# A change to a kernel

A Trainium2 kernel in raw Bass. Each change is traced through the code before it is run; then its result is given, and at the end why.

## The inputs

From the reference program:

~~~python
D_MODEL = 1024
BATCH = 1
SEQ = 512
DEPTH = 2
CHUNK = 64
N_HEADS_DN = 8
HEAD_DIM_DN = 128
KEY_WIDTH = N_HEADS_DN * HEAD_DIM_DN
SHORT_CONV = 4
CONV_CH = D_MODEL
DW_WIDTH = 31
D_FF = 2816
IN_COLS = 4 * KEY_WIDTH + 2 * N_HEADS_DN + 2 * CONV_CH + 2 * D_MODEL
EPS = 1e-6
kernel_name = 'hybrid_gdn_conformer_macaron_trunk'
_drawn_inputs = setup_inputs
def setup_inputs(seed: int = 0) -> dict:
    key = jax.random.key(seed)
    ks = jax.random.split(key, 24)
    def nrm(k, shape, scale):
        return jax.random.normal(k, shape, jnp.float32) * scale
    def gain(k, shape):
        return 1.0 + 0.02 * jax.random.normal(k, shape, jnp.float32)
    dt = jnp.exp(jax.random.uniform(ks[9], (DEPTH, N_HEADS_DN), jnp.float32,
                                    minval=float(np.log(1e-3)), maxval=float(np.log(1e-1))))
    return {
        'x': nrm(ks[0], (BATCH, SEQ, D_MODEL), 1.0),
        'ffn1_norm': gain(ks[1], (DEPTH, D_MODEL)),
        'ffn1_w_gate': nrm(ks[2], (DEPTH, D_MODEL, D_FF), D_MODEL ** -0.5),
        'ffn1_w_up': nrm(ks[3], (DEPTH, D_MODEL, D_FF), D_MODEL ** -0.5),
        'ffn1_w_down': nrm(ks[4], (DEPTH, D_FF, D_MODEL), D_FF ** -0.5),
        'mix_norm': gain(ks[5], (DEPTH, D_MODEL)),
        'w_in': nrm(ks[6], (DEPTH, D_MODEL, IN_COLS), D_MODEL ** -0.5),
        'qkv_conv_w': nrm(ks[7], (DEPTH, SHORT_CONV, 3 * KEY_WIDTH), SHORT_CONV ** -0.5),
        'a_log': jnp.log(jax.random.uniform(ks[8], (DEPTH, N_HEADS_DN), jnp.float32,
                                            minval=1.0, maxval=16.0)),
        'dt_bias': dt + jnp.log(-jnp.expm1(-dt)),
        'head_norm': gain(ks[10], (DEPTH, HEAD_DIM_DN)),
        'w_a_out': nrm(ks[11], (DEPTH, KEY_WIDTH, D_MODEL), KEY_WIDTH ** -0.5),
        'dw_conv_w': nrm(ks[12], (DEPTH, DW_WIDTH, CONV_CH), DW_WIDTH ** -0.5),
        'dw_conv_b': nrm(ks[13], (DEPTH, CONV_CH), 0.02),
        'conv_norm': gain(ks[14], (DEPTH, CONV_CH)),
        'w_b_out': nrm(ks[15], (DEPTH, CONV_CH, D_MODEL), CONV_CH ** -0.5),
        'w_o': nrm(ks[16], (DEPTH, D_MODEL, D_MODEL), D_MODEL ** -0.5),
        'ffn2_norm': gain(ks[17], (DEPTH, D_MODEL)),
        'ffn2_w_gate': nrm(ks[18], (DEPTH, D_MODEL, D_FF), D_MODEL ** -0.5),
        'ffn2_w_up': nrm(ks[19], (DEPTH, D_MODEL, D_FF), D_MODEL ** -0.5),
        'ffn2_w_down': nrm(ks[20], (DEPTH, D_FF, D_MODEL), D_FF ** -0.5),
        'final_norm': gain(ks[21], (D_MODEL,)),
    }
def setup_inputs(seed=0):
    import zlib
    import numpy as np
    out = dict(_drawn_inputs(seed))
    spreads = {}
    factors = {'ffn1_norm': 4.189,
     'mix_norm': 3.152,
     'head_norm': 24.451,
     'dw_conv_b': 11.435,
     'conv_norm': 36.358,
     'ffn2_norm': 15.62,
     'final_norm': 20.375}
    for name, (base, spread) in spreads.items():
        noise = np.random.default_rng([zlib.crc32(name.encode()), seed]).standard_normal(out[name].shape)
        drawn = base * np.exp(spread * noise) if base else spread * noise
        out[name] = __import__('jax').numpy.asarray(drawn.astype(out[name].dtype))
    for name, factor in factors.items():
        out[name] = (out[name] * factor).astype(out[name].dtype)
    return out
~~~

## The kernel

This version passes the check below. Parts that the changes do not touch are left out, as marked.

~~~python
from contextlib import ExitStack
import numpy as np
import concourse.bass as bass
from concourse import mybir
from concourse.alu_op_type import AluOpType as ALU
P = 128
DEPTH, SEQ, D, FF, HEADS = 2, 512, 1024, 2816, 8
KT = D // P
FT = FF // P
NC = SEQ // P
TAPS, SC = 31, 4
EPS = 1e-6
SLOTS = 4
UNIT = KT * P
# ... lines 15 to 17 left out
R_F1, R_D1, R_H, R_T, R_O, R_F2, R_D2, R_LAYER = 0, 11, 17, 29, 37, 39, 50, 56
V_F1, V_D1, V_T, V_O, V_F2, V_D2, V_LAYER = 0, 11, 17, 23, 25, 36, 42
G_LAYER = 14
PRE = 3
C_Q, C_K, C_V, C_G, C_AB, C_VAL, C_GT, C_GA, C_GB = 0, D, 2 * D, 3 * D, 4 * D, 4 * D + 16, 5 * D + 16, 6 * D + 16, 7 * D + 16
# ... lines 23 to 30 stand in the diff
    r, c = np.arange(P)[:, None], np.arange(P)[None, :]
# ... lines 32 to 39 stand in the diff
        self.sem, self.names, self.at, self.n = sem, names, {x: i + 1 for i, x in enumerate(names)}, 0
        assert len(self.at) == len(names)
    def step(self, name):
        assert self.names[self.n % len(self.names)] == name, (name, self.names[self.n % len(self.names)])
        self.n += 1
# ... lines 45 to 54 stand in the diff
LATE = 5
assert PE_ORDER.count("H") == 6 * HALVES, PE_ORDER.count("H")
# ... lines 57 to 72 stand in the diff
          dt_bias, head_norm, w_a_out, dw_conv_w, dw_conv_b, conv_norm, w_b_out, w_o, ffn2_norm,
          ffn2_w_gate, ffn2_w_up, ffn2_w_down, final_norm, consts, out):
    ds = bass.ds
    with ExitStack() as ctx:
        place = [(nc.sbuf_base + 63) // 64 * 64]
        def sb(name, shape, dt=F32):
            t = nc.alloc_sbuf_tensor_at(name, [P, *shape], dt, offset=place[0])
            place[0] += (4 * int(np.prod(shape)) + 63) // 64 * 64
            return t
        cst = sb("cst", [N_CONST, P])
        ident = cst[:, I_ID, :]
# ... lines 84 to 89 left out
        raw = [sb(f"raw{s}", [UNIT]) for s in range(SLOTS)]
        w_hi = [sb(f"w_hi{s}", [UNIT], F32R) for s in range(SLOTS)]
        w_lo = [sb(f"w_lo{s}", [UNIT], F32R) for s in range(SLOTS)]
# ... lines 93 to 96 left out
        sqb = [sb(f"sqb{i}", [SEQ]) for i in range(2)]
        nrm = sb("nrm", [4, NC])
        pw = sb("pw", [2, NC])
        hf = [sb(f"hf{i}", [SEQ]) for i in range(2)]
# ... lines 101 to 106 stand in the diff
        act_hi = sb("act_hi", [FT, SEQ], F32R)
        act_lo = sb("act_lo", [FT, SEQ], F32R)
        sg_f, a_f = hf, sqb
        ffn_end = place[0]
# ... lines 111 to 122 left out
        qa, ka, va = (sb(n, [SEQ]) for n in ("qa", "ka", "va"))
# ... lines 124 to 127 left out
        (qT, kT, dec, thv, attn, qd, NT, X, XT, Y) = (
            sb(n, [SEQ]) for n in "qT kT dec thv attn qd NT X XT Y".split())
        valb, gth, sgn, sgc, og = hf[0], hf[1], sqb[0], sqb[1], ssq
        S, R, VN = (sb(n, [P]) for n in ("S", "R", "VN"))
        hsc = sb("hsc", [HEADS, HS_N, NC])
        hs = sb("hs", [HS_N, NC])
        sm = sb("sm", [7, NC])
        ksum = sb("ksum", [NC])
# ... lines 136 to 147 left out
        kd = sb("kd", [SEQ])
        vs = sb("vs", [SEQ])
# ... lines 150 to 163 left out
        bank = [ctx.enter_context(nc.psum_tensor(f"bank{i}", [P, SEQ], F32)) for i in range(8)]
# ... lines 165 to 173 left out
        neg_done = sem("neg_done")
# ... lines 175 to 217 left out
        xy_seen = sem("xy_seen")
# ... lines 219 to 233 left out
        pe_dn = Steps(sem("pe_dn"), PE_STEPS)
        ve_dn = Steps(sem("ve_dn"), DVE_STEPS)
        ac_dn = Steps(sem("ac_dn"), ACT_STEPS)
        po_dn = Steps(sem("po_dn"), POOL_STEPS)
        pe_tl = Steps(sem("pe_tl"), PE_TAIL)
        ve_tl = Steps(sem("ve_tl"), DVE_TAIL)
        ac_tl = Steps(sem("ac_tl"), ["osq"])
        po_tl = Steps(sem("po_tl"), ["sum", "rs"])
        ac_ds = Steps(sem("ac_ds"), ACT_DENSE)
        ve_ds = Steps(sem("ve_ds"), DVE_DENSE)
        ve_sg = Steps(sem("ve_sg"), ["sg"])
        ve_cr = Steps(sem("ve_cr"), ["craw"])
        block = ctx.enter_context(nc.Block())
        X_TILES = 8 + 24 * DEPTH
        def chunked(t):
            return t[:, :].rearrange("p (c i) -> p c i", c=NC)
        def each_chunk(i):
# ... lines 251 to 256 stand in the diff
        def _(sp):
            sp.dma_start(cst[:, 0:1, :], consts[:, 0:1, :]).then_inc(ident_in, 16)
            for k in range(NC):
                sp.dma_start(raw[k][:, :], x[0, k * P:(k + 1) * P, :]).then_inc(x_in[k], 16)
            w_in_v = w_in.rearrange("l (k p) c -> l p k c", p=P)
            def unit(Rd, own, mine, c, src, kts=KT):
                if mine is not None:
                    if mine is lo_g:
                        sp.wait_ge(lo_g[c % SLOTS], (own + c // SLOTS) * 16)
# ... lines 266 to 268 left out
                sp.dma_start(dst, src).then_inc(raw_landed[c % SLOTS], 16)
# ... lines 270 to 283 left out
            sp.dma_start(cst[:, 1:, :], consts[:, 1:, :]).then_inc(const_in, 16)
# ... lines 285 to 338 left out
        def _(pe):
            def mm(o, a, b, start=True, stop=True, **kw):
                return nc.tensor.matmul(o, a, b, start=start, stop=stop, **kw)
# ... lines 342 to 404 left out
            for l in range(DEPTH):
# ... lines 406 to 435 left out
                            pe.wait_ge(ve_sg.sem, ve_sg.after(rd, "sg"))
# ... lines 437 to 447 left out
                def each(o, a, b, name):
                    for c in range(NC):
                        m = mm(o[:, c * P:c * P + P], a[:, c * P:c * P + P], b[:, c * P:c * P + P])
                    m.then_inc(*pe_dn.step(name))
                def turn(o, a, name):
                    for c in range(NC):
                        m = nc.tensor.transpose(o[:, c * P:c * P + P], a[:, c * P:c * P + P], ident)
                    m.then_inc(*pe_dn.step(name))
                def stage(name, rn):
                    def ve(n, r=rn):
                        pe.wait_ge(ve_dn.sem, ve_dn.after(r, n))
                    def ac(n, r=rn):
                        pe.wait_ge(ac_dn.sem, ac_dn.after(r, n))
                    if name == "gr":
# ... lines 462 to 464 left out
                        m.then_inc(*pe_dn.step(name))
                    elif name == "kt":
                        ve("kT")
                        turn(bank[1], kT, name)
                    elif name == "kk":
                        each(bank[2], kT, kT, name)
                    elif name == "kq":
                        ve("qT")
                        each(bank[3], kT, qT, name)
                    elif name == "vt":
                        ve("vT")
                        pe.wait_ge(ve_tl.sem, ve_tl.after(rn - 1, "og"))
                        turn(bank[4], va, name)
# ... lines 478 to 504 stand in the diff
                        t = slice(c * P, c * P + P)
                        ve(f"vn{c}")
                        pe.wait_ge(po_dn.sem, po_dn.after(rn, "qd"))
                        if c:
                            mm(bank[4][:, t], S[:, :], qd[:, t], stop=False)
                        m = mm(bank[4][:, t], VN[:, :], attn[:, t], start=(c == 0))
                        if c < NC - 1:
                            m = mm(bank[2][:, 0:P], kd[:, t], VN[:, :])
                        m.then_inc(*pe_dn.step(name))
                    elif name[0] == "p":
                        c = int(name[1:])
                        ve(f"s{c - 1}")
                        mm(bank[0][:, 0:P], kT[:, c * P:c * P + P], S[:, :]).then_inc(*pe_dn.step(name))
                def tail(name, rn):
                    if name == "so":
                        pe.wait_ge(po_tl.sem, po_tl.after(rn, "sum"))
                        pe.wait_ge(ve_tl.sem, ve_tl.after(rn - 1, "oF"))
                        for c in range(NC):
                            m = mm(bank[5][:, c:c + 1], attn[:, c * P:c * P + P], ones[:, 0:1])
                    else:
                        pe.wait_ge(po_tl.sem, po_tl.after(rn, "rs"))
                        for c in range(NC):
# ... lines 527 to 537 stand in the diff
                    else:
                        stage(name, rn)
                def head(dense, rn, before=True):
                    s = 0
                    for name in PE_ORDER:
                        if name == "H":
                            dense_half(s, *dense)
                            s += 1
                            if rn is None:
                                if s == HALVES:
                                    norm_stats(l * 3 + 1, 2)
                                elif s == HALVES + HALVES // 2:
                                    norm_spread(l * 4 + 1, 3)
                                elif s == 2 * HALVES:
                                    ab_columns()
                                elif s == 3 * HALVES:
                                    ab_turn()
                        elif rn is None:
                            continue
                        elif name in PE_TAIL:
                            if before:
                                tail(name, rn - 1)
                        else:
                            run_stage(name, rn)
# ... lines 562 to 606 left out
                with pe.Fori(0, N) as i:
                    for c in range(4):
                        pe.wait_ge(lo_v, l * (V_LAYER * 4) + i * 4 + ((V_T + 1) * 4 + c + 1 + SLOTS))
# ... lines 610 to 618 left out
                with pe.Fori(0, 2) as i:
                    for j in range(4):
                        pe.wait_ge(lo_v, l * (V_LAYER * 4) + i * 4 + (V_O * 4 + j + 1 + SLOTS))
# ... lines 622 to 629 left out
            for c in range(NC):
                for half in range(2):
# ... lines 632 to 634 left out
                    for k in range(4):
                        m = nc.tensor.transpose(bank[n % 2][:, k * P:k * P + P], xT[:, 4 * half + k, c * P:c * P + P], ident)
                    m.then_inc(fin_t, 1)
        @block.scalar
        def _(act):
            def hi(Rd, c, residue=False):
                act.wait_ge(raw_landed[c % SLOTS], Rd * 16 + 16 * (c // SLOTS + 1))
# ... lines 642 to 648 stand in the diff
                    act.wait_ge(ssq_done, rn * 7 + (m - 2))
                dst = ssq if m == 0 else sqb[m % 2]
                nc.scalar.activation(dst[:, :], xT[:, m, :], ACT.Square).then_inc(sq_done, 1)
            def norm_hi(l, ks):
                for k in ks:
                    act.wait_ge(hf_done, l * 8 + (k + 1))
                    nc.scalar.activation(g_hi[:, k, :], hb[k % 4][:, :], ACT.Copy).then_inc(ghi_done, 1)
            def x_hi(k, row):
                nc.scalar.activation(h_hi[:, k, :], xT[:, k, :], ACT.Copy, scale=pcol[:, k, row:row + 1]).then_inc(hhi_done, 1)
            def ffn(l, w, r_f, r_d, nrm_i, upd0):
                end = w == 1 and l == DEPTH - 1
                with act.Fori(0, FT // 2) as i:
                    Rd = l * R_LAYER + i + r_f
# ... lines 662 to 690 left out
            for l in range(DEPTH):
# ... lines 692 to 694 left out
                def ab_first():
                    act.wait_ge(ab_v, l * AB_V + 4)
                    nc.scalar.activation(abw[:, 1, :, :], abw[:, 1, :, :], ACT.Exp, scale=-1.0).then_inc(ab_a, 1)
                    nc.scalar.activation(abw[:, 5, :, :].rearrange("p h c -> p c h"), ab[:, :, 8:16], ACT.Tanh, scale=0.5).then_inc(ab_a, 1)
                    nc.scalar.activation(alb[:, 0, :], alb[:, 0, :], ACT.Exp).then_inc(ab_a, 1)
# ... lines 700 to 705 left out
                def dense_steps(t, Rd, c0, rd):
                    if rd == l * 8:
                        act.wait_ge(scaled, l * 6 + t + 1)
                    else:
                        act.wait_ge(used, Rd * 4 + (c0 + t + 1 + SLOTS))
                    if rd == l * 8 and t == 3:
                        act.wait_ge(hlo_g, l * 4 + 4)
                        act.wait_ge(hlo_v, l * 4 + 4)
                    bk = bank[6 + t % 2]
                    if rd is None:
                        if t == 0:
                            act.wait_ge(ve_dn.sem, ve_dn.after(l * 8 + 7, "vT"))
                            act.wait_ge(pe_dn.sem, pe_dn.after(l * 8 + 7, "vt"))
                        m = t // 2 + PRE * (t % 2)
                        nc.scalar.activation(mg[:, m, :], bk[:, :], ACT.Tanh, scale=0.5).then_inc(gate_done, 1)
                    elif t < 3:
                        n, dst, acc = (("q", q_raw, qa), ("k", k_raw, ka), ("v", v_raw, va))[t]
                        act.wait_ge(ve_ds.sem, ve_ds.after(rd - 1, f"{n}3"))
                        nc.scalar.activation(dst[:, SC - 1:], bk[:, :], ACT.Copy).then_inc(*ac_ds.step(f"{n}_raw"))
                        act.wait_ge(ve_dn.sem, ve_dn.after(rd - 1, f"{n}T"))
                        if n == "v":
                            act.wait_ge(pe_dn.sem, pe_dn.after(rd - 1, "vt"))
                        act.wait_ge(ve_ds.sem, ve_ds.after(rd, "dcol"))
                        w = PR_QKV + 3 * (SC - 1) + t
                        nc.scalar.activation(acc[:, :], bk[:, :], ACT.Copy, scale=dcol[:, w:w + 1]).then_inc(*ac_ds.step(f"{n}_tap"))
                    elif t == 3:
                        act.wait_ge(ve_cr.sem, ve_cr.after(rd - 1, "craw"))
                        nc.scalar.activation(gth[:, :], bk[:, :], ACT.Tanh, scale=0.5).then_inc(*ac_ds.step("g_th"))
                    elif t == 4:
                        act.wait_ge(ve_cr.sem, ve_cr.after(rd - 1, "craw"))
                        nc.scalar.activation(valb[:, :], bk[:, :], ACT.Copy).then_inc(*ac_ds.step("val"))
                    else:
                        act.wait_ge(ve_sg.sem, ve_sg.after(rd, "sg"))
                        nc.scalar.activation(gth[:, :], bk[:, :], ACT.Tanh, scale=0.5).then_inc(*ac_ds.step("gt_th"))
                def c_square(m, last=False):
                    act.wait_ge(taps, l * (8 * TAPS) + (m + 2) * TAPS)
                    if m >= 3:
# ... lines 743 to 748 stand in the diff
                    def ve(n, r=rn):
# ... lines 750 to 824 stand in the diff
                    for half in range(2):
                        head((Rh + p * 3 + 3, 6 * half, l * 8 + p * 2 + (2 + half)), l * 8 + p * 2 + (1 + half))
                Rt = l * R_LAYER + R_T
                head((Rt, 0, None), l * 8 + 7)
                def c_tanh(k):
# ... lines 830 to 832 left out
                    nc.scalar.activation(cth[k % 2][:, :], hb[k % 4][:, :], ACT.Tanh).then_inc(cth_done, 1)
                c_tanh(0)
                for k in range(KT):
# ... lines 836 to 838 left out
                    nc.scalar.activation(c_hi[:, k, :], hb[k % 4][:, :], ACT.Copy).then_inc(chi_done, 1)
# ... lines 840 to 844 left out
                def mg_round(k):
                    act.wait_ge(mg_done, l * 8 + (k + 2))
                    nc.scalar.activation(mg_hi[:, k, :], mg[:, k, :], ACT.Copy).then_inc(mghi_done, 1)
                def gates(m, last=False):
                    Rd = l * R_LAYER + m + (R_T + 3)
                    for c in range(4):
                        if last and c == 3:
                            act.wait_ge(used, Rd * 4 + (2 + 1 + SLOTS))
                            for k in range(KT - 1):
                                mg_round(k)
                        if c < 2:
                            act.wait_ge(used, Rd * 4 + (c + 1 + SLOTS))
                            act.wait_ge(clo_g, l * 4 + 4)
                            act.wait_ge(ta_done, l * (2 * N) + m * 2 + (c + 1))
                            nc.scalar.activation((thA, thB)[c][:, :], bank[c][:, :], ACT.Tanh, scale=0.5).then_inc(th_done, 1)
# ... lines 860 to 871 left out
        def _(dve):
            tt, ts, stt = nc.vector.tensor_tensor, nc.vector.tensor_scalar, nc.vector.scalar_tensor_tensor
# ... lines 874 to 906 left out
            def ffn(l, w, r_f, v_f, r_d, v_d, nrm_i, nf, row):
# ... lines 908 to 911 left out
                with dve.Fori(0, FT // 2) as i:
                    Rd, Vd = l * R_LAYER + i + r_f, l * V_LAYER + i + v_f
# ... lines 914 to 956 left out
            for l in range(DEPTH):
# ... lines 958 to 970 left out
                def scale(t):
# ... lines 972 to 979 left out
                    dve.wait_ge(ve_ds.sem, ve_ds.after(rd - 1, "v3"))
# ... lines 981 to 994 left out
                    dve.wait_ge(ac_dn.sem, ac_dn.after(rd - 1, "sgc"))
# ... lines 996 to 1054 left out
                def head(dense, hn, rn, before=True):
# ... lines 1056 to 1082 left out
                    def ac(n, r=rn):
                        dve.wait_ge(ac_dn.sem, ac_dn.after(r, n))
                    def pe_(n, r=rn):
                        dve.wait_ge(pe_dn.sem, pe_dn.after(r, n))
                    def po_(n, r=rn):
                        dve.wait_ge(po_dn.sem, po_dn.after(r, n))
                    def me(n, r=rn):
                        dve.wait_ge(ve_dn.sem, ve_dn.after(r, n))
                    def conv(t, j):
                        if not dense:
                            fill()
                            return
                        conv_tap(dense[0], t, j)
                    def silu_gate():
                        if not dense:
                            fill()
                            return
                        gate_product(dense[0])
# ... lines 1101 to 1107 stand in the diff
                                fill()
                            elif x in DVE_TAIL:
                                tail(x, rn - 1, hn - 1)
                            elif x == "g":
                                silu_gate()
                            elif x == "l":
                                late_tap()
                            elif x == "c":
                                conv_input()
                            else:
# ... lines 1118 to 1127 stand in the diff
                        dve.wait_ge(ab_v, (l + 1) * AB_V)
                        ts(hs[:, :, :], hsc[:, hn, :, :], 1.0, None, ALU.mult).then_inc(*ve_dn.step("hs"))
                        def act_of(n, src, dst, th):
                            ac(f"th{n}")
                            stt(out=dst[:, :], in0=th[:, :], scalar=1.0, in1=src[:, :], op0=ALU.add, op1=ALU.mult).then_inc(*ve_dn.step(f"{n}T"))
                        act_of("k", ka, kT, Y)
                        late_tap()
                        pe_("gr")
                        for c in range(NC):
                            a = ts(dec[:, c * P:c * P + P], bank[0][:, c * P:c * P + P], hs[:, HS_GC, c:c + 1], 0.0, ALU.subtract, ALU.min)
                        a.then_inc(*ve_dn.step("dmin"))
# ... lines 1139 to 1142 left out
                        ts(sm[:, 0, :], ksum[:, :], EPS, None, ALU.add).then_inc(*ve_dn.step("skE"))
                        me("skE")
                        nc.vector.reciprocal(sm[:, 1, :], sm[:, 0, :]).then_inc(*ve_dn.step("rden"))
                        me("rden")
                        tt(sm[:, 2, :], sm[:, 1, :], hs[:, HS_BETA, :], ALU.mult).then_inc(*ve_dn.step("bnk2"))
                        me("bnk2")
                        ts(sm[:, 6, :], sm[:, 2, :], -1.0, None, ALU.mult).then_inc(*ve_dn.step("neg"))
# ... lines 1150 to 1155 left out
                        a.then_inc(*ve_dn.step("NT"))
                        me("NT")
                        ac("XTI")
                        dve.sem_inc(xy_seen, 1)
                        nc.vector.copy_predicated(chunked(XT), where(I_M1T), chunked(NT)).then_inc(*ve_dn.step("x2T"))
# ... lines 1161 to 1198 left out
                        dve.wait_ge(ac_tl.sem, ac_tl.after(rn, "osq"))
                        a = stt(out=og[:, :], in0=bank[4][:, :], scalar=hnh[:, 0:1], in1=sgc[:, :], op0=ALU.mult, op1=ALU.mult)
                    elif name == "vE":
                        dve.wait_ge(pe_tl.sem, pe_tl.after(rn, "so"))
                        a = ts(sm[:, 4, :], bank[5][:, 0:NC], P * EPS * EPS, None, ALU.add)
                    elif name == "oF":
                        dve.wait_ge(pe_tl.sem, pe_tl.after(rn, "fb"))
# ... lines 1206 to 1272 left out
                def gates(m, last=False):
                    Rd = l * R_LAYER + m + (R_T + 3)
# ... lines 1275 to 1310 left out
        def _(pool):
            tt = nc.gpsimd.tensor_tensor
# ... lines 1313 to 1321 left out
            def sum_squares(done, sums, n, base, ms=None):
                for m in ms or range(1, n + 1):
# ... lines 1324 to 1326 left out
                    tt(ssq[:, :], ssq[:, :], sqb[m % 2][:, :], ALU.add).then_inc(sums, 1)
            def inverse_root(nf):
                pool.wait_ge(var_done, nf + 1)
                tt(nrm[:, 1, :], nrm[:, 0, :], pw[:, 0, :], ALU.pow).then_inc(rs_done, 1)
            def h_rest(l, k):
                pool.wait_ge(ghi_done, l * 8 + (k + 1))
                tt(g_lo[:, k, :], hb[k % 4][:, :], g_hi[:, k, :].bitcast(F32), ALU.subtract).then_inc(hlo_g, 1)
            pool.wait_ge(init, 4)
            for m in range(1, KT):
# ... lines 1336 to 1338 left out
                tt(ssq[:, :], ssq[:, :], x_sq[:, m, :], ALU.add).then_inc(ssq_done, 1)
            for l in range(DEPTH):
                inverse_root(l * 4)
                Rh = l * R_LAYER + R_H
# ... lines 1343 to 1347 left out
                lo(Rh, l * G_LAYER, SLOTS - 1)
                def c_sum(m):
# ... lines 1350 to 1352 left out
                    tt(csum[:, :], csum[:, :], csq[m % 2][:, :], ALU.add).then_inc(csq_done, 1)
                def head(Rd, G, c0, rn, before=True, gates=False):
                    def ac(n):
                        pool.wait_ge(ac_dn.sem, ac_dn.after(rn, n))
# ... lines 1357 to 1374 stand in the diff
                            h_rest(l, 4 * t + 2)
                        lo(Rd, G, c0 + t + 4)
                        if gates:
                            for m in ((1,), (2, 3), (4, 5), (6,))[t]:
                                c_sum(m)
                def square_sum(rn):
                    pool.wait_ge(ac_dn.sem, ac_dn.after(rn, "qsq"))
                    pool.wait_ge(ac_tl.sem, ac_tl.after(rn, "osq"))
                    tt(attn[:, :], attn[:, :], NT[:, :], ALU.add).then_inc(*po_tl.step("sum"))
                def mean_root(rn):
                    pool.wait_ge(ve_tl.sem, ve_tl.after(rn, "vE"))
                    tt(sm[:, 5, :], sm[:, 4, :], pw[:, 0, :], ALU.pow).then_inc(*po_tl.step("rs"))
# ... lines 1387 to 1401 left out
                for k in range(0, KT, 2):
                    pool.wait_ge(chi_done, l * 8 + (k + 1))
                    tt(c_lo[:, k, :], hb[k % 4][:, :], c_hi[:, k, :].bitcast(F32), ALU.subtract).then_inc(clo_g, 1)
                for k in range(0, KT, 2):
                    pool.wait_ge(mghi_done, l * 8 + (k + 1))
                    tt(mg_lo[:, k, :], mg[:, k, :], mg_hi[:, k, :].bitcast(F32), ALU.subtract).then_inc(mglo_g, 1)
# ... lines 1408 to 1414 left out
def kernel(**inputs):
# ... lines 1416 to 1419 left out
    for name in _INS + ["consts"]:
        a = constants() if name == "consts" else np.ascontiguousarray(inputs[name])
        arrays[f"in_{name}"] = a
        args.append(nc.dram_tensor(f"in_{name}", a.shape, mybir.dt.from_np(a.dtype), kind="ExternalInput").ap())
# ... lines 1424 to 1426 left out
~~~

## The check

Each version is built for the chip and then run in the instruction-level simulator with its race detector on. The run must end, and the outputs must be finite and agree with the reference within bounds. A version can fail by a data race, a semaphore race, a deadlock, NaN or inf, wrong values, a read of memory that it has not written, or a refusal by the build. The simulator fills memory that was never written with NaN and refuses most reads of bytes that still belong to an earlier tile.

## Change 1, to the kernel above

~~~diff
--- before.py
+++ after.py
@@ -23,8 +23,7 @@
 PR_DW, PR_B, PR_CN, PR_F1, PR_MIX, PR_F2, PR_QKV, PR_N = 0, 31, 32, 33, 34, 35, 36, 48
 I_ID, I_INCL, I_M1T, I_LV = 0, 1, 2, 3
 LEVELS = 6
-I_LASTT = I_LV + LEVELS
-N_CONST = I_LASTT + 1
+N_CONST = I_LV + LEVELS
 AB_V, AB_G = 15, 13
 HS_G, HS_GC, HS_NEG, HS_BETA, HS_KD, HS_GL, HS_N = 0, 1, 2, 3, 4, 5, 6
 def constants():
@@ -32,8 +31,7 @@
     mats = [r == c, r <= c, (r % 2 == 0) & (c == r + 1)]
     for lv in range(LEVELS):
         s = 2 << lv
-        mats.append(((r // s) % 2 == 1) & (c // s == r // s - 1))
-    mats.append(mats[-1].T)
+        mats.append(r // s == c // s)
     return np.ascontiguousarray(np.stack(mats, 1).astype(np.float32))
 class Steps:
     def __init__(self, sem, names):
@@ -45,10 +43,10 @@
         return self.sem, 1
     def after(self, rnd, name):
         return (rnd + 1) * len(self.names) + self.at[name]
-PE_ORDER = "H H gr H H kt kk H kq H so H H x2t vt H H y0 fb H H xy0".split()
+PE_ORDER = "H H gr H H kt kk H kq H so H H x2t vt H H xt0 y0 fb H H xy0".split()
 for _l in range(1, LEVELS):
-    PE_ORDER += f"H H H H xt{_l - 1} y{_l} H H H xy{_l}".split()
-PE_ORDER += "H H vn0 H H os0".split()
+    PE_ORDER += ("H H H " if _l < LEVELS - 1 else "H H H H ").split() + f"xt{_l} y{_l} H H H xy{_l}".split()
+PE_ORDER += "H H H xtf H H H vn0 H H os0".split()
 for _c in range(1, NC):
     PE_ORDER += f"H H p{_c} H H vn{_c} H H H os{_c}".split()
 HALVES = 12
@@ -57,16 +55,16 @@
 PE_STEPS = [x for x in PE_ORDER if x not in ("H", "so", "fb")]
 PE_TAIL = ["so", "fb"]
 DVE_STEPS = ["hs", "kT", "dmin", "qT", "skE", "rden", "bnk2", "neg", "NT", "x2T", "vT", "attnT"]
-DVE_STEPS += [f"x{_l}" for _l in range(LEVELS)]
+DVE_STEPS += [f"yd{_l}" for _l in range(LEVELS)]
 DVE_STEPS += ["vn0", "s0"]
 for _c in range(1, NC):
     DVE_STEPS += [f"r{_c}", f"vn{_c}"] + ([f"s{_c}"] if _c < NC - 1 else [])
 DVE_TAIL = ["og", "vE", "oF", "ohi", "olo"]
-ACT_STEPS = ["thk", "thq", "XTI", "thv", "ksq", "decT", "eg", "kd", "sgc", "X2", "Y0", "vs"]
-for _l in range(1, LEVELS):
-    ACT_STEPS += [f"XT{_l - 1}", f"Y{_l}"]
-ACT_STEPS += ["qsq"]
-POOL_STEPS = ["rk", "deci", "qd"]
+ACT_STEPS = ["thk", "thq", "XTI", "thv", "ksq", "decT", "eg", "kd", "sgc"]
+for _l in range(LEVELS):
+    ACT_STEPS += [f"XO{_l}", f"XE{_l}", f"XT{_l}"]
+ACT_STEPS += ["vs", "XF", "XTF", "qsq"]
+POOL_STEPS = ["rk", "deci", "n0", "n1", "qd"] + [f"n{_l}" for _l in range(2, LEVELS)]
 ACT_DENSE = ["q_raw", "q_tap", "k_raw", "k_tap", "v_raw", "v_tap", "g_th", "val", "gt_th"]
 DVE_DENSE = ["dcol", "q1", "q2", "q3", "k1", "k2", "k3", "v1", "v2", "v3"]
 def trunk(nc, x, ffn1_norm, ffn1_w_gate, ffn1_w_up, ffn1_w_down, mix_norm, w_in, qkv_conv_w, a_log,
@@ -101,6 +99,7 @@
         hnw = sb("hnw", [1])
         hnh = sb("hnh", [1])
         hb = [*hf, *sqb]
+        YD = sb("YD", [2 * P])
         arena = place[0]
         x_sq = sb("x_sq", [KT, SEQ])
         place[0] = arena
@@ -251,6 +250,11 @@
             return cst[:, i:i + 1, :].broadcast_to([P, NC, P])
         def where(i):
             return each_chunk(i).bitcast(mybir.dt.int32)
+        def alternate(t, lv, odd):
+            return t[:, :].rearrange("p (b t s) -> p b t s", t=2, s=2 << lv)[:, :, odd, :]
+        def packed(t, at, lv):
+            return t[:, at * 2 * P:at * 2 * P + 2 * P].rearrange("p (b s) -> p b s", s=2 << lv)
+        NO = [(t, i) for t in (Y, dec, thv) for i in range(2)]
         def whole(col):
             return col.broadcast_to([P, P])
         @block.sync
@@ -478,27 +482,36 @@
                     elif name == "x2t":
                         ve("x2T")
                         ac("eg")
-                        turn(bank[0], XT, name)
+                        for c in range(NC):
+                            t = slice(c * P, c * P + P)
+                            m = mm(bank[0][:, t], XT[:, t], ident, start=(c == 0), stop=(c == NC - 1), is_transpose=True)
+                        m.then_inc(*pe_dn.step(name))
                     elif name[0] == "y":
                         lv = int(name[1:])
-                        ac("X2")
-                        ac("kd")
-                        if lv:
-                            ve(f"x{lv - 1}")
-                        each(bank[1], NT, X, name)
+                        ac(f"XE{lv}")
+                        pe.wait_ge(po_dn.sem, po_dn.after(rn, f"n{lv}"))
+                        t, at = NO[lv]
+                        for q in range(2):
+                            m = mm(bank[1][:, q * P:q * P + P], t[:, (at * 2 + q) * P:(at * 2 + q + 1) * P], X[:, (2 + q) * P:(3 + q) * P])
+                        m.then_inc(*pe_dn.step(name))
                     elif name[:2] == "xy":
                         pass
+                    elif name == "xtf":
+                        ve("attnT")
+                        ac("XF")
+                        turn(bank[3], X, name)
                     elif name[:2] == "xt":
-                        ve("attnT")
-                        ve(f"x{name[2:]}")
-                        turn(bank[3], X, name)
+                        ac(f"XO{name[2:]}")
+                        for q in range(2):
+                            m = nc.tensor.transpose(bank[2][:, q * P:q * P + P], X[:, q * P:q * P + P], ident)
+                        m.then_inc(*pe_dn.step(name))
                     elif name[:2] == "vn":
                         c = int(name[2:])
                         ac("vs")
                         if c:
                             ve(f"r{c}")
                         else:
-                            ve(f"x{LEVELS - 1}")
+                            ac("XTF")
                         mm(bank[1][:, 0:P], XT[:, c * P:c * P + P], (R[:, :] if c else vs[:, 0:P])).then_inc(*pe_dn.step(name))
                     elif name[:2] == "os":
                         c = int(name[2:])
@@ -527,11 +540,14 @@
                             m = nc.tensor.transpose(bank[5][:, c * P:c * P + P], whole(sm[:, 5, c:c + 1]), ident)
                     m.then_inc(*pe_tl.step(name))
                 def xy(lv, rn):
-                    pe.wait_ge(ac_dn.sem, ac_dn.after(rn, f"Y{lv}"))
-                    if lv < LEVELS - 1:
-                        each(bank[2], XT, Y, f"xy{lv}")
-                    else:
-                        each(bank[2], Y, XT, f"xy{lv}")
+                    pe.wait_ge(ac_dn.sem, ac_dn.after(rn, f"XT{lv}"))
+                    pe.wait_ge(ve_dn.sem, ve_dn.after(rn, f"yd{lv}"))
+                    even = alternate(bank[0], lv, 0)
+                    nb = P // (2 << lv)
+                    for q in range(2):
+                        m = mm(even[:, q * nb:q * nb + nb, :], XT[:, q * P:q * P + P], YD[:, q * P:q * P + P].rearrange("p (b s) -> p b s", s=2 << lv),
+                               start=False, stop=True, skip_group_check=True)
+                    m.then_inc(*pe_dn.step(f"xy{lv}"))
                 def run_stage(name, rn):
                     if name.startswith("xy"):
                         xy(int(name[2:]), rn)
@@ -642,7 +658,9 @@
                 act.wait_ge(used, Rd * 4 + (c + 1))
                 nc.scalar.activation(w_hi[c % SLOTS][:, :], raw[c % SLOTS][:, :], ACT.Copy).then_inc(hi_done, 1)
                 if residue:
-                    nc.scalar.activation(w_lo[c % SLOTS][:, :], raw[c % SLOTS][:, :], ACT.Copy, scale=-1.0).then_inc(neg_done, 1)
+                    negative(c)
+            def negative(c):
+                nc.scalar.activation(w_lo[c % SLOTS][:, :], raw[c % SLOTS][:, :], ACT.Copy, scale=-1.0).then_inc(neg_done, 1)
             def square_x(rn, m, upd):
                 act.wait_ge(x_upd, upd)
                 if m >= 3:
@@ -743,6 +761,26 @@
                         act.wait_ge(csq_done, l * 7 + (m - 2))
                     dst = csum if m == 0 else csq[m % 2]
                     nc.scalar.activation(dst[:, :], c_all[:, m, :], ACT.Square).then_inc(cf_done, 1)
+                def first_head(dense):
+                    Rd, c0, rd = dense
+                    dense_steps(0, *dense)
+                    norm_hi(l, range(4))
+                    hi(Rd, c0 + 4, residue=True)
+                    for t in range(1, 5):
+                        if t == 3:
+                            ab_first()
+                        dense_steps(t, *dense)
+                        if t == 1:
+                            norm_hi(l, range(4, KT))
+                        hi(Rd, c0 + t + 4, residue=True)
+                    silu_halves(rd)
+                    dense_steps(5, *dense)
+                    hi(Rd, c0 + 9, residue=True)
+                def silu_halves(rd):
+                    act.wait_ge(pe_dn.sem, pe_dn.after(rd - 1, "xtf"))
+                    act.wait_ge(ve_ds.sem, ve_ds.after(rd, "k3"))
+                    nc.scalar.activation(Y[:, :], ka[:, :], ACT.Tanh).then_inc(*ac_dn.step("thk"))
+                    nc.scalar.activation(X[:, :], qa[:, :], ACT.Tanh).then_inc(*ac_dn.step("thq"))
                 def head(dense, rn):
                     Rd, c0, rd = dense
                     gates = rd is None
@@ -750,75 +788,83 @@
                         act.wait_ge(ve_dn.sem, ve_dn.after(r, n))
                     def pe_(n, r=rn):
                         act.wait_ge(pe_dn.sem, pe_dn.after(r, n))
-                    def level(lv):
-                        if lv:
-                            pe_(f"xt{lv - 1}")
-                            nc.scalar.activation(XT[:, :], bank[3][:, :], ACT.Copy).then_inc(*ac_dn.step(f"XT{lv - 1}"))
-                        pe_(f"y{lv}")
-                        nc.scalar.activation(Y[:, :], bank[1][:, :], ACT.Copy).then_inc(*ac_dn.step(f"Y{lv}"))
-                    if rn is not None:
-                        pe_("vn3", rn - 1)
-                        nc.scalar.activation(chunked(XT), each_chunk(I_ID), ACT.Copy).then_inc(*ac_dn.step("XTI"))
-                        act.wait_ge(ve_ds.sem, ve_ds.after(rn, "v3"))
-                        nc.scalar.activation(thv[:, :], va[:, :], ACT.Tanh).then_inc(*ac_dn.step("thv"))
-                        act.wait_ge(po_tl.sem, po_tl.after(rn - 1, "sum"))
-                        pe_("kt")
-                        for c in range(NC):
-                            a = nc.scalar.activation(NT[:, c * P:c * P + P], bank[1][:, c * P:c * P + P], ACT.Square, accum_out=ksum[:, c:c + 1])
-                        a.then_inc(*ac_dn.step("ksq"))
-                        ve("dmin")
-                        nc.scalar.activation(dec[:, :], dec[:, :], ACT.Exp).then_inc(*ac_dn.step("decT"))
-                        nc.scalar.activation(qd[:, :], bank[0][:, :], ACT.Exp).then_inc(*ac_dn.step("eg"))
-                        for c in range(NC):
-                            a = nc.scalar.activation(kd[:, c * P:c * P + P], bank[1][:, c * P:c * P + P], ACT.Copy, scale=hs[:, HS_KD, c:c + 1])
-                        a.then_inc(*ac_dn.step("kd"))
-                        act.wait_ge(ve_tl.sem, ve_tl.after(rn - 1, "og"))
-                        act.wait_ge(ve_sg.sem, ve_sg.after(rn, "sg"))
-                        nc.scalar.activation(sgc[:, :], sgn[:, :], ACT.Copy).then_inc(*ac_dn.step("sgc"))
-                        pe_("x2t")
-                        nc.scalar.activation(X[:, :], bank[0][:, :], ACT.Copy).then_inc(*ac_dn.step("X2"))
-                        level(0)
+                    def halves(lv):
+                        pe_(f"xy{lv - 1}" if lv else "x2t")
+                        nc.scalar.activation(packed(X, 0, lv), alternate(bank[0], lv, 1), ACT.Copy).then_inc(*ac_dn.step(f"XO{lv}"))
+                        nc.scalar.activation(packed(X, 1, lv), alternate(bank[0], lv, 0), ACT.Copy).then_inc(*ac_dn.step(f"XE{lv}"))
+                    def turned(lv):
+                        pe_(f"xt{lv}")
+                        nc.scalar.activation(XT[:, 0:2 * P], bank[2][:, 0:2 * P], ACT.Copy).then_inc(*ac_dn.step(f"XT{lv}"))
+                    def squares(*ms):
+                        if gates:
+                            for m in ms:
+                                c_square(m)
+                    pe_("vn3", rn - 1)
+                    nc.scalar.activation(chunked(XT), each_chunk(I_ID), ACT.Copy).then_inc(*ac_dn.step("XTI"))
+                    act.wait_ge(ve_ds.sem, ve_ds.after(rn, "v3"))
+                    nc.scalar.activation(thv[:, :], va[:, :], ACT.Tanh).then_inc(*ac_dn.step("thv"))
+                    act.wait_ge(po_tl.sem, po_tl.after(rn - 1, "sum"))
+                    pe_("kt")
+                    for c in range(NC):
+                        a = nc.scalar.activation(NT[:, c * P:c * P + P], bank[1][:, c * P:c * P + P], ACT.Square, accum_out=ksum[:, c:c + 1])
+                    a.then_inc(*ac_dn.step("ksq"))
+                    ve("dmin")
+                    nc.scalar.activation(dec[:, :], dec[:, :], ACT.Exp).then_inc(*ac_dn.step("decT"))
+                    nc.scalar.activation(qd[:, :], bank[0][:, :], ACT.Exp).then_inc(*ac_dn.step("eg"))
+                    for c in range(NC):
+                        a = nc.scalar.activation(kd[:, c * P:c * P + P], bank[1][:, c * P:c * P + P], ACT.Copy, scale=hs[:, HS_KD, c:c + 1])
+                    a.then_inc(*ac_dn.step("kd"))
+                    act.wait_ge(ve_tl.sem, ve_tl.after(rn - 1, "og"))
+                    act.wait_ge(ve_sg.sem, ve_sg.after(rn, "sg"))
+                    nc.scalar.activation(sgc[:, :], sgn[:, :], ACT.Copy).then_inc(*ac_dn.step("sgc"))
+                    halves(0)
+                    turned(0)
+                    halves(1)
                     dense_steps(0, *dense)
-                    if rn is not None:
-                        act.wait_ge(po_dn.sem, po_dn.after(rn, "rk"))
-                        pe_("vt")
-                        for c in range(NC):
-                            a = nc.scalar.activation(vs[:, c * P:c * P + P], bank[4][:, c * P:c * P + P], ACT.Copy, scale=sm[:, 3, c:c + 1])
-                        a.then_inc(*ac_dn.step("vs"))
-                    if rn is None:
-                        norm_hi(l, range(4))
-                    hi(Rd, c0 + 4, residue=True)
-                    for t in range(1, 5):
-                        if rn is None and t == 3:
-                            ab_first()
-                        if rn is not None:
-                            for lv in ((1, 2), (3, 4), (5,), ())[t - 1]:
-                                level(lv)
-                        if gates:
-                            c_square(2 * t - 2)
-                            if t < 4:
-                                c_square(2 * t - 1)
-                        dense_steps(t, *dense)
-                        if rn is None and t == 1:
-                            norm_hi(l, range(4, KT))
-                        hi(Rd, c0 + t + 4, residue=not gates or t < 4)
-                    if rn is not None:
-                        pe_(f"y{LEVELS - 1}")
-                        nc.scalar.activation(NT[:, :], qT[:, :], ACT.Square, scale=float(np.sqrt(P * EPS))).then_inc(*ac_dn.step("qsq"))
-                        if gates:
-                            c_square(KT - 1)
+                    turned(1)
+                    hi(Rd, c0 + 4)
+                    halves(2)
+                    turned(2)
+                    negative(c0 + 4)
+                    halves(3)
+                    squares(0, 1)
+                    dense_steps(1, *dense)
+                    turned(3)
+                    hi(Rd, c0 + 5)
+                    halves(4)
+                    turned(4)
+                    negative(c0 + 5)
+                    halves(5)
+                    squares(2, 3)
+                    dense_steps(2, *dense)
+                    turned(5)
+                    hi(Rd, c0 + 6)
+                    act.wait_ge(po_dn.sem, po_dn.after(rn, "rk"))
+                    pe_("vt")
+                    for c in range(NC):
+                        a = nc.scalar.activation(vs[:, c * P:c * P + P], bank[4][:, c * P:c * P + P], ACT.Copy, scale=sm[:, 3, c:c + 1])
+                    a.then_inc(*ac_dn.step("vs"))
+                    pe_(f"xy{LEVELS - 1}")
+                    nc.scalar.activation(X[:, :], bank[0][:, :], ACT.Copy).then_inc(*ac_dn.step("XF"))
+                    pe_("xtf")
+                    nc.scalar.activation(XT[:, :], bank[3][:, :], ACT.Copy).then_inc(*ac_dn.step("XTF"))
+                    negative(c0 + 6)
+                    squares(4, 5)
+                    dense_steps(3, *dense)
+                    hi(Rd, c0 + 7, residue=True)
+                    squares(6)
+                    dense_steps(4, *dense)
+                    hi(Rd, c0 + 8, residue=not gates)
+                    nc.scalar.activation(NT[:, :], qT[:, :], ACT.Square, scale=float(np.sqrt(P * EPS))).then_inc(*ac_dn.step("qsq"))
+                    squares(KT - 1)
                     if not gates:
-                        pe_(f"xy{LEVELS - 1}", rd - 1)
-                        act.wait_ge(ve_ds.sem, ve_ds.after(rd, "k3"))
-                        nc.scalar.activation(Y[:, :], ka[:, :], ACT.Tanh).then_inc(*ac_dn.step("thk"))
-                        nc.scalar.activation(X[:, :], qa[:, :], ACT.Tanh).then_inc(*ac_dn.step("thq"))
+                        silu_halves(rd)
                     dense_steps(5, *dense)
-                    if rn is not None:
-                        pe_("os3")
-                        nc.scalar.activation(attn[:, :], bank[4][:, :], ACT.Square, scale=float(np.sqrt(1.0 / P))).then_inc(*ac_tl.step("osq"))
+                    pe_("os3")
+                    nc.scalar.activation(attn[:, :], bank[4][:, :], ACT.Square, scale=float(np.sqrt(1.0 / P))).then_inc(*ac_tl.step("osq"))
                     hi(Rd, c0 + 9, residue=not gates)
                 Rh = l * R_LAYER + R_H
-                head((Rh, 0, l * 8), None)
+                first_head((Rh, 0, l * 8))
                 ab_exps()
                 head((Rh, 6, l * 8 + 1), l * 8)
                 for p in range(3):
@@ -1101,7 +1147,7 @@
                     first = ("l", "l")
                     behind = [("c", (0, 0), "oF", (0, 1), "ohi", (0, 2)), ("olo", "t", "t", "t", "t"),
                               ("t", (1, 0), "t", (1, 1), "t", (1, 2)), ("t", "t", "t", "t", "t", "t"),
-                              ((2, 0), "t", (2, 1), "t", (2, 2), "t"), ()]
+                              ((2, 0), "t", (2, 1), "t", (2, 2), "t"), ("t", "t")]
                     def put(items):
                         for x in items:
                             if x == "t" or x in DVE_TAIL and not (dn and before):
@@ -1118,10 +1164,9 @@
                                 conv(*x)
                     def level(lv):
                         if dn:
-                            pe_(f"xy{lv}")
-                            t, at = (X, I_LV + lv) if lv < LEVELS - 1 else (XT, I_LASTT)
-                            dve.sem_inc(xy_seen, 1)
-                            nc.vector.copy_predicated(chunked(t), where(at), chunked(bank[2])).then_inc(*ve_dn.step(f"x{lv}"))
+                            pe_(f"y{lv}")
+                            tt(YD[:, :].rearrange("p (q c) -> p q c", q=2), bank[1][:, 0:2 * P].rearrange("p (q c) -> p q c", q=2),
+                               cst[:, I_LV + lv:I_LV + lv + 1, :].broadcast_to([P, 2, P]), ALU.mult).then_inc(*ve_dn.step(f"yd{lv}"))
                         put(behind[lv])
                     if dn:
                         me("vn3", rn - 1)
@@ -1357,18 +1402,26 @@
                     def ve(n):
                         pool.wait_ge(ve_dn.sem, ve_dn.after(rn, n))
                     if rn is not None:
+                        def odd_columns(lv):
+                            nc.gpsimd.tensor_copy(packed(*NO[lv], lv), alternate(NT, lv, 1)).then_inc(*po_dn.step(f"n{lv}"))
                         if before:
                             square_sum(rn - 1)
                         ve("skE")
                         tt(sm[:, 3, :], sm[:, 0, :], pw[:, 1, :], ALU.pow).then_inc(*po_dn.step("rk"))
+                        ac("decT")
+                        tt(chunked(attn), chunked(dec), each_chunk(I_INCL), ALU.mult).then_inc(*po_dn.step("deci"))
+                        ve("NT")
+                        odd_columns(0)
+                        odd_columns(1)
                         if before:
                             mean_root(rn - 1)
-                        ac("decT")
-                        tt(chunked(attn), chunked(dec), each_chunk(I_INCL), ALU.mult).then_inc(*po_dn.step("deci"))
                         lo(Rd, G, c0 + 3)
                         ac("eg")
                         ve("qT")
                         tt(qd[:, :], qd[:, :], qT[:, :], ALU.mult).then_inc(*po_dn.step("qd"))
+                        ve("vT")
+                        for lv in range(2, LEVELS):
+                            odd_columns(lv)
                     for t in range(4):
                         if rn is None and t < 2:
                             h_rest(l, 4 * t)
~~~

### Trace

1. Hunks in order.
- Constants: `N_CONST = I_LV + LEVELS` = 9; `mats` has 3+6 entries; level masks become block-diagonal.
- Step lists: `xt{l}` for every level, `xtf`, `yd{l}`, `XO/XE/XT{l}`, `XF`, `XTF`, `n0..n5`.
- `YD` [2·128] is allocated before `arena`; helpers `alternate`, `packed`, `NO` over Y, dec, thv.
- PE: `x2t` opens bank0 once; `y` uses bank1, `xt` bank2, `xtf` bank3, `xy` accumulates into bank0.
- ACT: `first_head`, `silu_halves`, a new `head` order, a split `negative`.
- DVE: `level` becomes a masked multiply bank1→YD; the last `behind` gains two fillers.
- Pool: `deci` moves ahead of `mean_root`; column copies are added.

2. Algebra. At lv=0, s=2; `packed` gives 512/4=128 blocks of 2, which is 256 columns, 64 per chunk. For q=0 the y matmul has NT's odd columns of chunks 0 and 1 as lhsT and X's even columns as rhs, giving 128×128. The mask `r // s == c // s` keeps matching pairs, which also removes cross-chunk blocks. XT_q is indexed by packed odd column, so `xy` gives X22·N21·X11 in odd rows, even columns. At lv=5, s=64, nb=2, and two q cover the four even blocks of bank0. Shapes [P, nb, s] agree on both sides.

3. Does bank0 accumulate or overwrite? `start=(c == 0)` clears the bank once. Chunks 1–3 find clear bits, overwrite and set them; the Trainium skill's PSUM page reports that an fp32 transpose sets its bits. `xy` with `start=False` then adds everywhere. The added positions were zero or hold the wanted old value. Sound.

4. Step order. ACT emits XTI, thv, ksq, decT, eg, kd, sgc, then XO0 XE0 XT0 XO1 XE1 … XT5, then vs, XF, XTF, qsq, with thk/thq opening the next round. That equals `ACT_STEPS`. Pool emits rk, deci, n0, n1, qd, n2–n5, equal to `POOL_STEPS`. PE has xt0 y0 xy0 … xt5 y5 xy5 xtf vn0. Six of the seven H moved are balanced: levels 1–4 keep 4+3=7 minus one each, level 5 has 4+3, then `H H H xtf H H H` replaces `H H`, so the total is unchanged (−4+4=0), as the `count("H")` assertion needs.

5. Bank and buffer reuse in the loop.
- bank1: y0 waits XE0, behind kd. y1 waits XE1, which waits xy0, which waits yd0. Closed.
- bank2: xt1 waits XO1, behind XT0's read. xt0 follows x2t, which waits x2T, behind NT.
- X: XO1 overwrites the low half only after xy0, behind xt0 and y0 on PE. At lv=5, XF waits xy5.
- XT: XT1 comes after xt1, behind xy0. XTF follows xtf.
- YD: yd1 waits y1, behind xy0.
- X and Y for thq/thk: `silu_halves` waits `xtf` of rd−1.

6. Storage borrowed by NO. n0/n1 write Y after `ve("NT")`, later than kT, the last reader of tanh k. n2–n5 write dec and thv after `ve("vT")`; dec's Pool reader is deci, earlier and on the same partitions. qsq overwrites NT only behind `pe_("xy5")`, behind y5's wait for n5. Can dec be rewritten too early next round? DVE's dmin follows yd5, which waited y5. Whether `mg` overlays thv sits in left-out lines.

7. Deadlock around the tail. Pool now runs n0 and n1 before `mean_root`. n0 needs only NT, and NT does not need rs by any printed line. `fb` on PE waits rs; rs waits vE; vE waits `so`; `so` waits sum, which Pool issues first. No printed cycle appears. `after(-1, …)` for the first round is used in untouched waits as well (`ve_dn.after(rd - 1, "vT")` at rd=0).

8. The moved `deci`. It writes all of `attn`: `tt(chunked(attn), chunked(dec), ...)`. Who still reads the old contents? `square_sum(rn - 1)` put the sum of squares there, and PE's `so` reads it: `mm(bank[5][:, c:c + 1], attn[:, c * P:c * P + P], ones[:, 0:1])`. Before the change, `mean_root` stood between: its wait on `vE` implies `pe_tl "so"` finished, because DVE's vE waits `pe_tl.after(rn, "so")`. That wait now comes after deci.

9. What orders `so` before deci now? Pool's waits ahead of deci are `qsq`, `osq`, `skE` and `decT`.
- decT: ACT waits `kt` and `dmin`; dmin waits `gr`. On PE the order is gr, kt, kk, kq, then `so`, so gr and kt say nothing of `so`.
- skE: it needs ksum (ACT, after kt) and follows qT on DVE. qT enables kq, which precedes `so`, so this too is on the wrong side.
- sum: `so` waits for it, so it only orders `so` after square_sum.
Thus no printed edge runs from `so` to deci. Take rn=1: Pool issues sum, rk, deci; PE may still be in its dense H between kq and `so`, or reading attn.

10. Could DVE's tail step `vE` sit before skE and close it? Lines 1139–1142 are left out, so this cannot be excluded. The printed lines lean against it: `vE` is not between `me("vn3")` and dmin, and the old Pool program waited skE before vE, matching a DVE order with vE later. NT's wait comes after deci and does not help.

11. Remaining places. `YD` is DVE-written from one PSUM input and an SBUF constant, legal. The Pool copies are SBUF to SBUF. Net space is +1024−512 bytes. `vs` still waits rk and vt, and vn0 waits both vs and XTF. The split `negative(c0+4)` follows its `hi` before the next slot use.

12. Weighing. Algebra, flags, step counts and the new loop's reuse close. The moved `deci` loses the wait that kept it behind PE's read of `attn`; only an unseen placement of vE could restore it. The forecast is a data race on `attn` between Pool's deci of one round and PE's `so` for the previous round.

Verdict before the run: it fails with a data race (chance of passing: 36 in 100).

### Result

The version failed with a data race.

~~~text
RaceCondition: Single-core race (core 0)
WRITE(dec_96) without proper synchronization with prior op READ(dec_96) which is Pool instruction #36, but this WRITE is only synchronized with Pool instructions through #30.
Prior Instruction I-17198 :  PL TensorTensor wait:S[ac_dn]>=37 out=[dt.float32@attn_98_set:[[512, 128], [1, 512]]] in=[dt.float32@dec_96_set:[[512, 128], [1, 512]], dt.float32@cst_49_set+128:[[1152, 128], [0, 4], [1, 128]]] op=AluOpType.mult  update:S[po_dn]++1
Current Instruction I-17209 :  PL TensorCopy wait:S[ve_dn]>=39 out=[dt.float32@dec_96_set:[[512, 128], [1, 256]]] in=[dt.float32@NT_100_set+8:[[512, 128], [16, 32], [1, 8]]]  update:S[po_dn]++1
~~~

## Trying a fix

The current instruction is n2: `ve("vT")` gives 28 + 11 = 39, and `packed(*NO[2], 2)` overwrites `dec` columns 0–255. The prior one, Pool #36, is deci, waiting 31 + 6 = 37 for decT and reading all of `dec`. Waiting for vT proves only Pool work through #30. The added `for lv in range(2, LEVELS)` copies set this off; program order and equal partitions do not order them. A Pool wait for qd counts deci, n0, n1 and qd, and covers n3 too. The moved deci repeats the slip on `attn`: no printed wait follows the sum write and PE's so read of the previous round. Waiting for so, itself behind sum, supplies both, without returning deci behind `mean_root`.

~~~diff
--- before.py
+++ after.py
@@ -1410,4 +1410,6 @@
                         tt(sm[:, 3, :], sm[:, 0, :], pw[:, 1, :], ALU.pow).then_inc(*po_dn.step("rk"))
                         ac("decT")
+                        if before:
+                            pool.wait_ge(pe_tl.sem, pe_tl.after(rn - 1, "so"))
                         tt(chunked(attn), chunked(dec), each_chunk(I_INCL), ALU.mult).then_inc(*po_dn.step("deci"))
                         ve("NT")
@@ -1421,4 +1423,5 @@
                         tt(qd[:, :], qd[:, :], qT[:, :], ALU.mult).then_inc(*po_dn.step("qd"))
                         ve("vT")
+                        pool.wait_ge(po_dn.sem, po_dn.after(rn, "qd"))
                         for lv in range(2, LEVELS):
                             odd_columns(lv)
~~~

The qd wait includes deci's increment, so n2 and n3 follow its read; no later `po_dn` increment has been issued by then. The so wait puts deci behind both uses of `attn`. It should add no cycle: so needs sum, already issued, and the kernel before the change reached so through vE before deci. No space or step count changes. Remaining risks are storage overlays in left-out lines, such as `mg`, and bank0's untested accumulation. Chance of passing: 66 in 100.

The patched version passed the check.

The run confirms both waits together: the message's pair is ordered and nothing further was reported, though it was not run on a chip. The qd wait orders more than that pair needs, since deci's count would do. The so wait was not tested alone. Left-out DVE lines may already order it, so that it cures a race on `attn` is unproven. The try overstates the gap on `attn`: ACT waits for `sum` of the previous round before it issues decT, so Pool's wait for decT already covered the sum write. Only PE's so read had no printed order before deci.

## Why change 1 failed

The deciding rule is the message's: issue order on Pool does not order a rewrite behind an earlier Pool read; a wait on a completion count or an explicit drain must. In the printed lines of the kernel before the change, Pool only reads dec and never rewrites it, so this pair did not exist there.

On a chip this pair is likely harmless. The GPSIMD page says a core starts instruction N+1 after finishing its share of N, and both operands span 128 partitions of the same tensor, so each core rewrites only partitions it has itself read. Not run on a chip.

The trace in hindsight. The outcome was reached by a wrong cause: the trace blamed `attn`, read by PE's `so`; the message names dec, read and rewritten by Pool.

Step 6 is false in what it concludes: "dec's Pool reader is deci, earlier and on the same partitions" closed the real pair by issue order, which the checker does not accept. Step 12 repeats the error where it counts "the new loop's reuse" among what closes.
Step 4 is false at "Six of the seven H moved are balanced": four H are removed and four added; its −4+4=0 is right.

Steps 8–10 decided the forecast. The `attn` exposure was not reported: the run stopped in round 0, while the trace placed it at rn=1. The patched version lacks it, since it waits for `pe_tl.after(rn - 1, "so")` before `deci`. Whether left-out DVE code ordered it already (step 10) stays open, as no run had the dec wait without this one.

To carry over. When a change makes an engine reuse a buffer as scratch, list that engine's own earlier reads of the buffer too, and find a completion wait or an explicit drain for each: this checker does not take Pool issue order as either.
